# A change to a kernel

A Trainium2 kernel in raw Bass for eight cores. Each change is traced through the code before it is run; then its result is given, and at the end why.

## The inputs

From the reference program:

~~~python
D_MODEL = 1024
BATCH = 1
SEQ = 1024
DEPTH = 1
CHUNK = 64
RMS_EPS = 1e-6
LN_EPS = 1e-5
D_FF = 2816
DN_HEADS = 8
DN_DK = 128
DN_DV = 128
DN_CONV = 4
DN_QK = DN_HEADS * DN_DK
DN_V = DN_HEADS * DN_DV
GM_GROUPS = 8
GM_WIDTH = 1024
GM_CH = GM_WIDTH // GM_GROUPS
GM_CHUNK = 128
D_IN = 2 * DN_QK + 2 * DN_V + 2 * DN_HEADS + 2 * GM_WIDTH + 2 * D_MODEL
kernel_name = "hybrid_deltanet_gmlp_macaron"
_drawn_inputs = setup_inputs
def setup_inputs(seed: int = 0) -> dict:
    key = jax.random.key(seed)
    ks = iter(jax.random.split(key, 32))
    f32 = jnp.float32
    def dense(shape, fan_in):
        return jax.random.normal(next(ks), shape, f32) * (fan_in ** -0.5)
    def gain(shape):
        return 1.0 + 0.05 * jax.random.normal(next(ks), shape, f32)
    L = DEPTH
    x = jax.random.normal(next(ks), (BATCH, SEQ, D_MODEL), f32)
    ffn1_norm_w = gain((L, D_MODEL))
    ffn1_w_gate = dense((L, D_MODEL, D_FF), D_MODEL)
    ffn1_w_up = dense((L, D_MODEL, D_FF), D_MODEL)
    ffn1_w_down = dense((L, D_FF, D_MODEL), D_FF)
    mix_norm_w = gain((L, D_MODEL))
    w_in = dense((L, D_MODEL, D_IN), D_MODEL)
    dn_conv_w = dense((L, DN_CONV, 2 * DN_QK + DN_V), DN_CONV)
    dn_a_log = jnp.log(jax.random.uniform(next(ks), (L, DN_HEADS), f32, 1.0, 16.0))
    dt = jnp.exp(jax.random.uniform(next(ks), (L, DN_HEADS), f32, np.log(1e-3), np.log(1e-1)))
    dn_dt_bias = dt + jnp.log(-jnp.expm1(-dt))
    dn_out_norm_w = gain((L, DN_DV))
    dn_w_o = dense((L, DN_V, D_MODEL), DN_V)
    sgu_norm_w = gain((L, GM_WIDTH))
    sgu_norm_b = 0.02 * jax.random.normal(next(ks), (L, GM_WIDTH), f32)
    sgu_w_s = 0.5 * dense((L, GM_GROUPS, GM_CHUNK, GM_CHUNK), GM_CHUNK)
    sgu_b = gain((L, GM_GROUPS, GM_CHUNK))
    gmlp_w_o = dense((L, GM_WIDTH, D_MODEL), GM_WIDTH)
    w_out = dense((L, D_MODEL, D_MODEL), D_MODEL)
    ffn2_norm_w = gain((L, D_MODEL))
    ffn2_w_gate = dense((L, D_MODEL, D_FF), D_MODEL)
    ffn2_w_up = dense((L, D_MODEL, D_FF), D_MODEL)
    ffn2_w_down = dense((L, D_FF, D_MODEL), D_FF)
    final_norm_w = gain((D_MODEL,))
    return {"x": x, "ffn1_norm_w": ffn1_norm_w, "ffn1_w_gate": ffn1_w_gate, "ffn1_w_up": ffn1_w_up,
            "ffn1_w_down": ffn1_w_down, "mix_norm_w": mix_norm_w, "w_in": w_in, "dn_conv_w": dn_conv_w,
            "dn_a_log": dn_a_log, "dn_dt_bias": dn_dt_bias, "dn_out_norm_w": dn_out_norm_w,
            "dn_w_o": dn_w_o, "sgu_norm_w": sgu_norm_w, "sgu_norm_b": sgu_norm_b, "sgu_w_s": sgu_w_s,
            "sgu_b": sgu_b, "gmlp_w_o": gmlp_w_o, "w_out": w_out, "ffn2_norm_w": ffn2_norm_w,
            "ffn2_w_gate": ffn2_w_gate, "ffn2_w_up": ffn2_w_up, "ffn2_w_down": ffn2_w_down,
            "final_norm_w": final_norm_w}
def setup_inputs(seed=0):
    import zlib
    import numpy as np
    out = dict(_drawn_inputs(seed))
    spreads = {}
    factors = {'dn_out_norm_w': 3.534,
     'sgu_norm_w': 8.0,
     'sgu_norm_b': 32.94,
     'sgu_b': 3.664,
     'ffn2_norm_w': 3.222}
    for name, (base, spread) in spreads.items():
        noise = np.random.default_rng([zlib.crc32(name.encode()), seed]).standard_normal(out[name].shape)
        drawn = base * np.exp(spread * noise) if base else spread * noise
        out[name] = __import__('jax').numpy.asarray(drawn.astype(out[name].dtype))
    for name, factor in factors.items():
        out[name] = (out[name] * factor).astype(out[name].dtype)
    return out
~~~

## The kernel

This version passes the check below. Parts that the changes do not touch are left out, as marked.

~~~python
import concourse.bass as bass
import numpy as np
from concourse import mybir
from contextlib import ExitStack
P = 128
CORES = 8
SEQ = 1024
OWN = SEQ // CORES
HALVES = 2
HALF = SEQ // HALVES
D = 1024
DT = D // P
# ... lines 13 to 15 left out
HEADS = 8
TAPS = 4
C = 128
NCH = HALF // C
# ... lines 20 to 29 left out
LATE = 3
# ... lines 31 to 39 left out
STAGES = ("G", "tk", "kk", "KS") + tuple(f"{n}{l}" for l in range(1, 5) for n in ("xp", "up")) + (
    "x5", "u5", "x6", "u6", "TR", "Kv")
# ... lines 42 to 44 left out
class Unit:
    def __init__(self, kind, p, i, g, u, slots, kts):
        self.kind, self.p, self.i, self.g, self.u, self.slots, self.kts = kind, p, i, g, u, slots, kts
class Plan:
    def __init__(self):
        self.units, self.kts, self.at = [], [], {}
    def unit(self, kind, p=0, i=0, g=0, kts=()):
        n = len(self.kts)
        x = Unit(kind, p, i, g, len(self.units), list(range(n, n + len(kts))), list(kts))
        self.units.append(x)
        self.kts += [(x, s) for s in range(len(kts))]
        self.at[kind, p, i, g] = x
        return x
def make_plan():
    plan = Plan()
    ffn, kv = [], []
    for p in range(HALVES):
# ... lines 62 to 67 left out
        ffn.append(f)
        names = [("k", h) for h in range(HEADS)]
        names.insert(2, ("ab", 0))
        names += [("v", h) for h in range(HEADS if p == 0 else HEADS - LATE)]
        for kind, after in (("abT", 1), ("cum", 2)) + ((("xs", 1), ("xd", 3)) if p == 0 else ()):
# ... lines 73 to 75 left out
    def blocks(out, kind, n, slots=DT // KPS):
        for b in range(n):
            x = plan.unit(kind, 0, b, 0, [KPS] * slots)
            out += [(x, s) for s in range(slots)]
    def bare(out, kind):
        out += [(plan.unit(kind, 0, b), None) for b in range(NB)]
    mid += [(plan.unit("v", 1, hd, 0, [DT]), 0) for hd in range(HEADS - LATE, HEADS)]
# ... lines 83 to 94 left out
    def paired(out, kind):
        both = [plan.unit(kind, 0, b) for b in range(2)]
        per = DT // KPS // 2
        for part in range(2):
            for x in both:
                for s in range(part * per, part * per + per):
                    x.slots.append(len(plan.kts))
                    x.kts.append(KPS)
                    plan.kts.append((x, s))
                    out.append((x, s))
    paired(tail, "ya")
    paired(tail, "wo")
    paired(tail, "gu2")
    for b in range(2, GU2):
        x = plan.unit("gu2", 0, b, 0, [KPS] * (DT // KPS))
        tail += [(x, s) for s in range(DT // KPS)]
    blocks(tail, "dn2", NB, FT // KPS)
    return plan, ffn, kv, mid, tail
def cost(piece):
    u, s = piece
    return {"k": 4, "v": 4, "gate": 4, "up": 4, "down": 4, "q": 2}.get(u.kind, 1 if s is not None else 0.4)
def spread_over(pieces, chunks, stages, chunk_weights):
    places = [(c, s) for c in chunks for s in STAGES]
    weights = [w * stages.get(s[:2], 1) for w in chunk_weights for s in STAGES]
    out, done, took, reached = {}, 0, 0.0, 0.0
    scale = sum(map(cost, pieces)) / sum(weights)
    for place, w in zip(places, weights):
        reached += w * scale
        n = done
        while n < len(pieces) and (took + cost(pieces[n]) / 2 <= reached or place == places[-1]):
            took += cost(pieces[n])
# ... lines 126 to 138 stand in the diff
    first_wo, first_gu2 = U["wo", 0, 0, 0].slots[0], U["gu2", 0, 0, 0].slots[0]
    ctx = ExitStack()
    with ctx:
        KB = 1024
        here = [(nc.sbuf_base + 63) // 64 * 64]
        def region(size):
            at = here[0]
            here[0] += (size + 31) // 32 * 32
            return at
        def tile(name, shape, dt, at):
            return nc.alloc_sbuf_tensor_at(name, shape, dt, offset=at)
        def new(name, shape, dt=f32):
            return tile(name, shape, dt, region(int(np.prod(shape[1:])) * 4))
        XH_AT, XL_AT, HH_AT, HL_AT, H_AT, K_AT, V_AT = (region(16 * KB) for _ in range(7))
        half = [P, DT, HALF]
        xh, xl = tile("xh", half, f32r, XH_AT), tile("xl", half, f32r, XL_AT)
        hh, hl = tile("hh", half, f32r, HH_AT), tile("hl", half, f32r, HL_AT)
        h = tile("h", half, f32, H_AT)
        kf, vf = tile("kf", half, f32, K_AT), tile("vf", half, f32, V_AT)
        DN_AT = here[0]
        dn = {(n, g): new(f"dn_{n}{g}", [P, HG, w]) for n, w in (
            ("S", P), ("TT", P), ("Tf", 2 * B32), ("X", P), ("D", P), ("AT", P), ("Ktm", P), ("V", P), ("NT", P),
            ("TTc", B32), ("Tc", B32), ("Xc", B32), ("X6", 2 * B32)) for g in range(2)}
        DN_SIZE = here[0] - DN_AT
        bound, blocks = new("bound", [P, P]), new("blocks", [P, 6, B32])
# ... lines 164 to 169 left out
        def tail_tile(name, dt):
            e_at[0] += 4 * KB
            assert e_at[0] <= DN_AT + DN_SIZE
            return tile(name, [P, DT * P], dt, e_at[0] - 4 * KB)
        raws += [tail_tile(f"w_raw{s}", f32) for s in range(RAW_RING, RAW_RING + 2)]
        raws += [tile(f"w_raw{RAW_RING + 2 + j}", [P, DT * P], f32, at) for j, at in enumerate(
# ... lines 176 to 179 left out
        raws += [tile(f"w_raw{len(raws) + j}", [P, DT * P], f32, at + 4 * KB * (j % 4)) for j, at in enumerate(
# ... lines 181 to 199 left out
        for n in range(len(plan.kts)):
            b = raw_buffer(n)
            raw_of.append(b)
            seen[b] = seen.get(b, 0) + 1
            raw_fills.append(2 if b in RAW_YA else seen[b])
            raw_after.append(user.get(b))
# ... lines 206 to 217 left out
        lnb, la, ngb, eg, kd, gl = (new(n, [P, NCH * HEADS]) for n in ("lnb", "la", "ngb", "eg", "kd", "gl"))
# ... lines 219 to 222 left out
        assert here[0] <= nc.sbuf_usable_end, (here[0], nc.sbuf_usable_end)
# ... lines 224 to 255 left out
        bank = {(g, n): aux[2 * g + n][:, :].rearrange("p (h i) -> p h i", h=HG) for g in range(2) for n in range(2)}
# ... lines 257 to 268 left out
        setup, delta_zero, pad, masks_r = sem("setup"), sem("delta_zero"), sem("pad"), sem("masks_r")
# ... lines 270 to 273 left out
        l2 = {n: sem(f"l2_{n}") for n in ("sq", "sum", "ln", "inv", "used")}
        ab = {n: sem(f"ab_{n}") for n in ("z", "act", "dve", "cols", "gv", "gact")}
        ds = {n: sem(f"dn_{n}") for n in (
            "G", "D", "tk", "Kd", "kk", "NT", "L0", "TT", "T", "qk", "AT", "qS", "qd", "tv", "V",
            "KS", "eKS", "Rr", "xp", "X", "up", "x5", "X5", "u5", "T5", "x6", "X6", "u6", "T6", "TR", "vn", "o", "Kv",
# ... lines 279 to 286 left out
        for units in kv:
            for u in units:
                if u.kind in ("k", "v"):
                    conv_index[u] = len(conv_index)
        for u, _s in mid:
# ... lines 292 to 298 left out
        late = {u for u, _s in mid if u in conv_index}
        Q_SILU = conv_index[U["q", 1, 0, 0]]
        def bank_read(u):
# ... lines 302 to 316 left out
            if k == "qs":
                return l2["used"], L2_Q + u.i + 1
# ... lines 319 to 327 left out
        def cols(t, g, c):
            o = (c % NCH) * HEADS + HG * g
            return bc_row(t[:, o:o + HG], P)
        def head_col(t, g, c, hd):
            o = (c % NCH) * HEADS + HG * g + hd
            return t[:, o:o + 1]
        def heads(g):
            return slice(HG * g, HG * g + HG)
        def own_chunk(c):
            return slice((c % NCH) * C, (c % NCH) * C + C)
        LAST = 2 * NCH - 1
        V_LATER = (NCH, LAST)
        lane = slice(LANE_A, LANE_A + HEADS)
        def l2_batch(p, b):
            return [(p * HEADS + hd, hd) for hd in range(HG * b, HG * b + HG)]
        def by_pool(n):
            return plan.kts[n][0].kind in ("k", "ab", "v")
        def lo_done(n):
            return w_ready_pool if by_pool(n) else w_ready, sum(by_pool(m) == by_pool(n) for m in range(n + 1) if not plain(m))
        def hi_done(n):
            return w_hi_done, sum(not plain(m) for m in range(n + 1))
        def released(use):
            n, role = use
            return slot_used(n) if role == "split" or plain(n) else lo_done(n)
        def slot_used(n):
            u, s = plan.kts[n]
            if s == len(u.slots) - 1:
# ... lines 355 to 362 stand in the diff
        h2_flips = {(U["wo", 0, 1, 0], 2): 0, (U["gu2", 0, 0, 0], 1): 1}
        hidden_after = {(U["gu2", 0, b + 1, 0], 3): b for b in range(1, GU2 - 1)}
        hidden_after[U["gu2", 0, 2, 0], 1] = 0
        hidden_after[U["dn2", 0, 0, 0], 3] = GU2 - 1
        def hidden_bank(b):
            return bank[b // 2 % 2, b % 2][:, 0:2, :]
        def split_lead(n):
            return SPLIT_RING - 1 if first_mid <= n < first_wo else SPLIT_RING if n < first_mid else SPLIT_RING_E
        def slot_source(n):
            u, s = plan.kts[n]
            if u.kind == "down":
                t0 = sum(FF_GROUPS[:u.g])
                return w_down1[u.i][:, t0:t0 + u.kts[0], :].rearrange("p k m -> p (k m)")
            t = {"gate": w_gate1, "up": w_up1, "q": w_q, "k": w_k, "v": w_v}.get(u.kind)
            if t is not None:
                return t[u.i].rearrange("p k m -> p (k m)")
            if u.kind == "ab":
                return w_ba.rearrange("p k m -> p (k m)")
            if u.kind in PROJ:
                return w_mix[PROJ.index(u.kind) * NB + u.i, s]
            return {"yb": w_yb, "ya": w_ya, "wo": w_out, "gu2": w_gu2, "dn2": w_dn2}[u.kind][u.i, s]
        def slot_width(n):
            u, s = plan.kts[n]
            if u.kind == "ab":
                return DT * AB
# ... lines 388 to 390 left out
        def _(sp):
# ... lines 392 to 395 left out
            for n in range(1, len(plan.kts)):
                b, before = raw_of[n], raw_after[n]
                if before is not None:
                    sp.wait_ge(*released(before))
                if n == first_tail:
                    sp.wait_ge(acc_done, U["v", 1, HEADS - 1, 0].u + 1)
                if n >= first_gu2 and b >= RAW_RING and before is None:
# ... lines 403 to 417 left out
        def _(pool):
# ... lines 419 to 432 left out
            for n in filter(by_pool, range(len(plan.kts))):
                u = plan.kts[n][0]
                if u is U["ab", 0, 0, 0]:
# ... lines 436 to 442 left out
                for at in range(0, w, BLK // 2):
                    part = slice(at, at + BLK // 2)
                    last = tt(los[b][:, part], raws[r][:, part], his[b][:, part].bitcast(f32), ALU.subtract)
                last.then_inc(w_ready_pool, 1)
                if u is U["k", 0, 3, 0]:
# ... lines 448 to 465 left out
        def _(act):
            A = nc.scalar.activation
            done = [0]
            def splits(through):
                while done[0] <= min(through, len(plan.kts) - 1):
                    n = done[0]
                    done[0] += 1
                    if plain(n):
                        continue
                    w, b, r = slot_width(n), split_of[n], raw_of[n]
                    act.wait_ge(w_loaded[r], 16 * raw_fills[n])
                    for use in split_after[n]:
                        act.wait_ge(*released(use))
                    A(his[b][:, 0:w], raws[r][:, 0:w], ACT.Copy).then_inc(w_hi_done, 1)
            def ahead(n):
                splits(n + split_lead(n))
# ... lines 482 to 485 left out
            def root(i, source, ready=None):
                act.wait_ge(*(ready or (nm["sums"], (i + 1) // 2 + 1)))
                A(col[i][:, 0:NCH], source[:, 0:NCH], ACT.Sqrt, bias=consts[:, 0:1], scale=1.0 / D).then_inc(nm["root"], 1)
# ... lines 489 to 491 left out
            def ffn_piece(u):
                ahead(u.slots[0])
                if u.kind == "gate":
                    act.wait_ge(ff["gate"], ffi(u) + 1)
                    A(gate_s[:, :], gate_s[:, :], ACT.Silu).then_inc(ff["silu"], 1)
                elif u.kind == "up":
                    act.wait_ge(ff["prod"], ffi(u) + 1)
                    A(hh[:, u.i - sum(FF_GROUPS[:u.g]), :], up_s[:, :], ACT.Copy).then_inc(ff["hi"], 1)
                elif u.g == len(FF_GROUPS) - 1:
                    i = 2 * u.p + 1
                    act.wait_ge(ff["down"], dni(u) + 1)
                    A(xh[:, u.i, :], h[:, u.i, :], ACT.Copy, scale=vecs[:, V_NM + u.i:V_NM + u.i + 1]).then_inc(nm["hi"], 1)
                    square(i, u.i)
            def l2_inverse(batch):
                for e, j in batch:
                    act.wait_ge(l2["sum"], e + 1)
                    A(aux[j % HG][:, :], aux[j % HG][:, :], ACT.Ln, bias=consts[:, 2:3]).then_inc(l2["ln"], 1)
                for e, j in batch:
                    act.wait_ge(l2["ln"], e + 1)
                    A(aux[j % HG][:, :], aux[j % HG][:, :], ACT.Exp, scale=-0.5).then_inc(l2["inv"], 1)
            def l2_square(e, t, w):
                act.wait_ge(cv["silu"], conv_index[w] + 1)
                if e >= 2:
                    act.wait_ge(l2["sum"], e - 1)
                A((gate_s, up_s)[e % 2][:, :], t, ACT.Square).then_inc(l2["sq"], 1)
            def beta_decay(p):
                act.wait_ge(ab["z"], p + 1)
                A(ab_y[0:AB, :], ab_z[0:AB, :], ACT.Copy).then_inc(ab["act"], 1)
                A(ab_t[0:AB, :], ab_z[0:AB, :], ACT.Abs, bias=vecs[0:AB, V_DT:V_DT + 1]).then_inc(ab["act"], 1)
                A(a_rate[lane, 0:1], vecs[lane, V_AL:V_AL + 1], ACT.Exp).then_inc(ab["act"], 1)
                act.wait_ge(ab["act"], 5 * p + 2)
                A(ab_t[0:AB, :], ab_t[0:AB, :], ACT.Exp, scale=-1.0).then_inc(ab["act"], 1)
                act.wait_ge(ab["act"], 5 * p + 4)
                A(ab_t[0:AB, :], ab_t[0:AB, :], ACT.Ln, bias=consts[0:AB, 4:5]).then_inc(ab["act"], 1)
            def kv_pieces(p):
                for u in kv[p]:
                    at = u.kind, u.i
                    a = acc[u.u % NACC]
                    if at == ("k", 1):
                        root(2 * p + 1, aux[0])
                    if u.kind == "ab":
                        broadcast(2 * p + 1, aux[0])
                    if u.kind == "xs":
                        root(2, a, (acc_done, u.u + 1))
                    if u.kind == "xd":
                        broadcast(2, a, (acc_done, u.u + 1))
                    if u.kind == "cum":
                        act.wait_ge(ab["gv"], 2 * p + 2)
                        A(eg[:, :], a[:, 0:NCH * HEADS], ACT.Exp).then_inc(ab["gact"], 1)
                        A(gl[:, :], a[:, NCH * HEADS:2 * NCH * HEADS], ACT.Exp).then_inc(ab["gact"], 1)
                        A(kd[:, :], kd[:, :], ACT.Exp).then_inc(ab["gact"], 1)
# ... lines 543 to 555 stand in the diff
                        act.wait_ge(cv["done"], conv_index[w] + 1)
                        t = {"k": kf, "v": vf}[w.kind][:, w.i, :]
                        A(t, t, ACT.Silu).then_inc(cv["silu"], 1)
                        if w.kind == "k" and w.i < HG:
                            l2_square(p * HEADS + w.i, kf[:, w.i, :], w)
                    if u.kind == "k" and u.i >= HG + 2:
                        l2_square(p * HEADS + u.i - 2, kf[:, u.i - 2, :], U["k", p, u.i - 2, 0])
                    if at == ("k", 3):
                        beta_decay(p)
                    if at == ("k", 5):
                        l2_inverse(l2_batch(p, 0))
                    if at == ("v", 4 - 2 * p):
                        l2_inverse(l2_batch(p, 1))
                        if p:
                            for k in range(DT):
                                A(xn[:, k, 0:XN], h[:, k, HALF - XN:HALF], ACT.Copy, scale=vecs[:, V_NM + k:V_NM + k + 1])\
                                    .then_inc(pr["xn"], 1)
            def stage(c, s):
                for g in range(2):
                    B = lambda n: dn[n, g][:, :, :]
                    if s == "G":
                        act.wait_ge(ds["G"], dv(c, g))
                        if c:
                            act.wait_ge(ds["NT"], dv(c - 1, g))
                        for hd in range(HG):
                            last = A(dn["D", g][:, hd, :], bank[g, 1][:, hd, :], ACT.Exp, bias=head_col(ngb, g, c, hd))
# ... lines 582 to 605 left out
                    elif s == "x6":
                        act.wait_ge(ds["x6"], dv(c, g))
# ... lines 608 to 615 left out
            def mid_piece(u, s):
                if s is not None:
                    ahead(u.slots[s])
                    if s < len(u.slots) - 1:
                        return
                rc = col[3][:, NCH - 1:NCH]
                o = slice(BLK * u.i, BLK * u.i + BLK)
                if u.kind in PROJ:
                    act.wait_ge(acc_done, u.u + 1)
                    dst = {"gv": gv, "gu": gu, "go": go, "ga": ga, "gb": gb}[u.kind]
                    f = {"gv": ACT.Gelu, "gu": ACT.Gelu, "go": ACT.Silu}.get(u.kind, ACT.Sigmoid)
# ... lines 627 to 630 left out
                elif u.kind == "q" and u.i % HG == HG - 1:
# ... lines 632 to 636 left out
                    A(q_sq[b][:, :], t, ACT.Square).then_inc(l2["sq"], 1)
                elif u.kind == "qs" and u.i == NB - 1:
                    for b in range(NB):
                        t = acc[U["qs", 0, b, 0].u % NACC]
                        act.wait_ge(acc_done, U["qs", 0, b, 0].u + 1)
                        A(t[:, :], t[:, :], ACT.Ln, bias=consts[:, 2:3]).then_inc(l2["ln"], 1)
                    for b in range(NB):
                        t = acc[U["qs", 0, b, 0].u % NACC]
                        act.wait_ge(l2["ln"], L2_Q + b + 1)
                        A(t[:, :], t[:, :], ACT.Exp, scale=-0.5, bias=consts[:, 3:4]).then_inc(l2["inv"], 1)
# ... lines 647 to 659 left out
            splits(0)
# ... lines 661 to 663 left out
            for k in range(DT):
# ... lines 665 to 667 left out
                splits(START_SPLITS[k])
            splits(3)
            for u in ffn[0]:
                if u.u == 0:
                    root(0, aux[0])
                    ahead(u.slots[0])
                    broadcast(0, aux[0])
                ffn_piece(u)
            kv_pieces(0)
            for c in range(NCH):
                for s in STAGES:
                    stage(c, s)
                    for u, _s in fill[c, s]:
                        ffn_piece(u)
            kv_pieces(1)
            for c in range(NCH, 2 * NCH):
                for s in STAGES:
                    stage(c, s)
                    for u, part in fill[c, s]:
# ... lines 687 to 704 left out
            def tail_piece(u, s):
                ahead(u.slots[s])
                last = s == len(u.slots) - 1
# ... lines 708 to 749 left out
        def _(dve):
# ... lines 751 to 753 left out
            def splits(through):
                while done[0] <= min(through, len(plan.kts) - 1):
                    n = done[0]
                    done[0] += 1
                    if plain(n) or by_pool(n):
                        continue
                    w, b, r = slot_width(n), split_of[n], raw_of[n]
                    dve.wait_ge(*hi_done(n))
                    TT(los[b][:, 0:w], raws[r][:, 0:w], his[b][:, 0:w].bitcast(f32), sub).then_inc(w_ready, 1)
            def ahead(n):
                splits(n + split_lead(n))
# ... lines 765 to 776 left out
            def inverse(i):
                dve.wait_ge(nm["root"], i + 1)
                nc.vector.reciprocal(col[i][:, 0:NCH], col[i][:, 0:NCH]).then_inc(nm["inv"], 1)
                dve.wait_ge(nm["inv"], i + 1)
                TT(total[:, :].rearrange("p (c i) -> p c i", c=NCH), bc_mid(ident[:, :], NCH), bc_row(col[i][:, 0:NCH], P), mult)\
# ... lines 782 to 789 left out
            def ffn_piece(u):
                hidden_low()
                a = acc[u.u % NACC]
                i = 2 * u.p
                if u.kind == "gate":
                    if u.i == 0:
                        dve.wait_ge(nm["rstd"], i + 1)
                    dve.wait_ge(acc_done, u.u + 1)
                    TT(gate_s[:, :], a[:, :], rstd[0][:, :], mult).then_inc(ff["gate"], 1)
                elif u.kind == "up":
                    dve.wait_ge(acc_done, u.u + 1)
                    if ffi(u):
                        dve.wait_ge(ff["ready"], ffi(u))
                    TT(up_s[:, :], a[:, :], rstd[0][:, :], mult).then_inc(ff["up"], 1)
                    dve.wait_ge(ff["up"], ffi(u) + 1)
                    dve.wait_ge(ff["silu"], ffi(u) + 1)
                    TT(up_s[:, :], gate_s[:, :], up_s[:, :], mult).then_inc(ff["prod"], 1)
                    hidden.append(u)
                else:
                    last = u.g == len(FF_GROUPS) - 1
                    if last and u.i == 0:
                        zero_total(i + 1)
                    dve.wait_ge(acc_done, u.u + 1)
                    STT(h[:, u.i, :], a[:, :], 0.5, h[:, u.i, :], mult, add).then_inc(ff["down"], 1)
                    if last:
                        dve.wait_ge(ff["down"], dni(u) + 1)
                        low(i + 1, u.i, V_NM)
                        add_square(i + 1, u.i)
                ahead(u.slots[0])
# ... lines 819 to 823 left out
            def conv(u):
                row = {"q": 0, "k": HEADS, "v": 2 * HEADS}[u.kind] + u.i
                a = acc[u.u % NACC]
                n = HALF - (OWN0 if u.kind == "q" else 0)
                dst = {"k": kf, "v": vf, "q": qf}[u.kind][:, u.i, :]
                kept = None if u.kind == "q" else halo[:, row - HEADS, 0:TAPS - 1]
                dve.wait_ge(acc_done, u.u + 1)
                if conv_index[u]:
                    dve.wait_ge(cv["done"], conv_index[u])
                src = conv_late if u in late else conv_in
                if u.kind == "q":
                    TT(src[:, 0:XN], a[:, 0:XN], rstd[1][:, HALF - XN:], mult).then_inc(cv["in"], 1)
                else:
                    if u.p:
                        dve.wait_ge(pad, 2 + row - HEADS + 1)
                        TT(src[:, 0:TAPS - 1], kept, ones[:, 0:TAPS - 1], mult).then_inc(pad, 1)
                    else:
                        TT(kept, a[:, n - TAPS + 1:n], rstd[1][:, n - TAPS + 1:n], mult).then_inc(pad, 1)
                    TT(src[:, TAPS - 1:TAPS - 1 + n], a[:, :], rstd[1][:, :], mult).then_inc(cv["in"], 1)
                    if u.p:
                        dve.wait_ge(pad, 2 + 2 * HEADS + row - HEADS + 1)
                dve.wait_ge(cv["in"], conv_index[u] + 1)
                tap = V_CW + row * TAPS
                part = a[:, 0:n]
                step(TS(part, src[:, TAPS - 1:TAPS - 1 + n], vecs[:, tap + TAPS - 1:tap + TAPS], None, mult))
                for j in range(TAPS - 2, 0, -1):
                    step(STT(part, src[:, j:j + n], vecs[:, tap + j:tap + j + 1], part, mult, add))
                STT(dst, src[:, 0:n], vecs[:, tap:tap + 1], part, mult, add).then_inc(cv["done"], 1)
            def l2_scale(batch, t):
                for e, j in batch:
                    dve.wait_ge(l2["inv"], e + 1)
                    TT(t(j), t(j), aux[j % HG][:, :], mult).then_inc(l2["used"], 1)
            def kv_pieces(p):
                if p == 0:
                    nc.vector.memset(conv_in[:, 0:TAPS - 1], 0.0).then_inc(pad, 1)
                    nc.vector.memset(la[:, :], 0.0).then_inc(pad, 1)
                    dve.wait_ge(pad, 2)
                for u in kv[p]:
                    at = u.kind, u.i
                    a = acc[u.u % NACC]
                    if at == ("k", 1):
                        inverse(2 * p + 1)
                    if u.kind == "xs":
                        inverse(2)
                    if u.kind == "abT":
                        dve.wait_ge(acc_done, u.u + 1)
                        t = a[:, 0:NCH * AB].rearrange("p (c x) -> p c x", c=NCH)
                        for dst, lanes in ((lnb, slice(0, HEADS)), (la, lane)):
                            nc.vector.tensor_copy(dst[:, :].rearrange("p (c h) -> p c h", c=NCH), t[:, :, lanes])\
                                .then_inc(ab["cols"], 1)
                    if u.kind == "cum":
                        dve.wait_ge(acc_done, u.u + 1)
                        dve.wait_ge(ab["cols"], 2 * p + 2)
                        TT(ngb[:, :], lnb[:, :], a[:, 0:NCH * HEADS], sub).then_inc(ab["gv"], 1)
                        dve.wait_ge(ab["gv"], 2 * p + 1)
                        TT(kd[:, :], a[:, NCH * HEADS:2 * NCH * HEADS], ngb[:, :], add).then_inc(ab["gv"], 1)
# ... lines 880 to 894 stand in the diff
                        dve.wait_ge(ab["act"], 5 * p + 5)
                        TS(ab_y[lane, :], ab_z[lane, :], vecs[lane, V_DT:V_DT + 1], 0.0, add, ALU.max).then_inc(ab["dve"], 1)
                        TS(ab_y[0:HEADS, :], ab_z[0:HEADS, :], 0.0, None, ALU.min).then_inc(ab["dve"], 1)
                        dve.wait_ge(ab["dve"], 5 * p + 1)
                        TT(ab_y[lane, :], ab_y[lane, :], ab_t[lane, :], add).then_inc(ab["dve"], 1)
                        dve.wait_ge(ab["dve"], 5 * p + 2)
                        TT(ab_y[0:HEADS, :], ab_y[0:HEADS, :], ab_t[0:HEADS, :], sub).then_inc(ab["dve"], 1)
                        dve.wait_ge(ab["dve"], 5 * p + 3)
# ... lines 903 to 909 stand in the diff
            def flat(t):
                return t[:, :, :].rearrange("p h i -> p (h i)")
            def stage(c, s):
                both = [(g, lambda n, g=g: dn[n, g][:, :, :]) for g in range(2)]
                if s == "tk":
                    if c % NCH == 0:
                        dve.wait_ge(ab["gact"], 3 * (c // NCH) + 3)
                        last_v = HEADS - 1 - (LATE if c else 0)
                        dve.wait_ge(cv["done"], conv_index[U["v", c // NCH, last_v, 0]] + 1)
                        if c == 0:
                            dve.wait_ge(pad, 2 + 2 * HEADS)
                    for g, B in both:
                        dve.wait_ge(ds["tk"], dv(c, g))
                        TT(B("Ktm"), bank[g, 0], cols(kd, g, c), mult).then_inc(ds["Kd"], 1)
                elif s == "kk":
                    for g, B in both:
                        dve.wait_ge(ds["D"], dv(c, g))
                        dve.wait_ge(ds["kk"], dv(c, g))
                        TT(B("NT"), bank[g, 1], B("D"), mult).then_inc(ds["NT"], 1)
                    if c == LAST:
                        for g, B in both:
                            dve.wait_ge(ds["qk"], g + 1)
                            TT(B("AT"), bank[g, 0], B("D"), mult).then_inc(ds["AT"], 1)
                    for g, B in both:
                        dve.wait_ge(ds["NT"], dv(c, g))
# ... lines 935 to 952 left out
                elif s == "x6":
# ... lines 954 to 978 left out
            def mid_piece(u, s):
                if u in late:
                    conv(u)
                if s is not None:
                    ahead(u.slots[s])
                    if s < len(u.slots) - 1:
# ... lines 985 to 988 left out
                if u.kind == "qs" and u.i == NB - 1:
                    for b in range(NB):
                        t = qf[:, heads(b), :].rearrange("p h i -> p (h i)")
                        dve.wait_ge(l2["inv"], L2_Q + b + 1)
                        TT(t, t, acc[U["qs", 0, b, 0].u % NACC][:, :], mult).then_inc(l2["used"], 1)
# ... lines 994 to 1028 left out
            splits(0)
            for k in range(DT):
                low(0, k, V_N1)
            for k in range(DT):
                add_square(0, k, first_sq[k % 2])
                splits(START_SPLITS[k])
            dve.wait_ge(cst_in, 80)
            for u in ffn[0]:
                if u.u == 0:
                    inverse(0)
                    splits(3)
                ffn_piece(u)
# ... lines 1041 to 1045 left out
            for c in range(NCH):
                for s in STAGES:
                    stage(c, s)
                    for u, _s in fill[c, s]:
                        ffn_piece(u)
            hidden_low()
            kv_pieces(1)
            for c in range(NCH, 2 * NCH):
                for s in STAGES:
                    stage(c, s)
                    for u, part in fill[c, s]:
# ... lines 1057 to 1082 left out
            def tail_piece(u, s):
                ahead(u.slots[s])
                last = s == len(u.slots) - 1
# ... lines 1086 to 1135 left out
        def _(pe):
            MM = nc.tensor.matmul
            def bank_free(u):
                if u.u >= NACC:
                    pe.wait_ge(*bank_read(plan.units[u.u - NACC]))
            def features(u, a, z_, ready=None):
                n = u.slots[0]
# ... lines 1143 to 1150 left out
                for k in range(kt):
                    if ready is not None:
# ... lines 1153 to 1157 left out
            def positions(u, s, a, z_, ready=None):
                n = u.slots[s]
# ... lines 1160 to 1165 left out
                for j in range(KPS):
                    k = s * KPS + j
                    if ready is not None:
                        for rs, rv in ready(k):
                            pe.wait_ge(rs, rv)
                    first, end = k == 0, s == len(u.slots) - 1 and j == KPS - 1
# ... lines 1172 to 1174 left out
                last.then_inc(acc_done if s == len(u.slots) - 1 else w_used, 1)
            def query(u):
                n = u.slots[0]
# ... lines 1178 to 1185 left out
            def plain_positions(u, s, a, ready=None):
                n = u.slots[s]
# ... lines 1188 to 1191 left out
                for j in range(KPS):
                    k = s * KPS + j
                    if ready is not None:
                        pe.wait_ge(*ready(k))
                    end = s == len(u.slots) - 1 and j == KPS - 1
                    last = MM(acc[u.u % NACC][:, :], a(k), w[:, j, :], start=k == 0, stop=end)
                last.then_inc(acc_done if s == len(u.slots) - 1 else w_used, 1)
            def carry():
                pe.sem_inc(carrier, 1)
            def sums(i, t, unit_done=None):
                pe.wait_ge(nm["added"], DT * i + DT)
                for c in range(NCH):
                    last = MM(t[:, c:c + 1], total[:, c * P:c * P + P], ones[:, 0:1], start=True, stop=True)
                last.then_inc(nm["sums"] if unit_done is None else unit_done, 1)
            def spread(i, t, unit_done=None):
                pe.wait_ge(nm["diag"], i + 1)
                MM(t[:, :], ones[:, :], total[:, :], start=True, stop=True)\
                    .then_inc(nm["bc"] if unit_done is None else unit_done, 1)
            def ffn_piece(u):
                if u.kind in ("gate", "up"):
                    features(u, xh, xl, ready=(nm["ready"], DT * 2 * u.p) if u.kind == "gate" and u.i == 0 else None)
                    if u.u in (1, 2):
                        (sums if u.u == 1 else spread)(0, aux[0])
                else:
                    t0 = u.p * FT + sum(FF_GROUPS[:u.g])
                    features(u, hh, hl, ready=(ff["ready"], t0) if u.i == 0 else None)
            def l2_sum(e, j):
                pe.wait_ge(l2["sq"], e + 1)
                MM(aux[j % HG][:, :], ones[:, :], (gate_s, up_s)[e % 2][:, :], start=True, stop=True).then_inc(l2["sum"], 1)
            def kv_pieces(p):
                if p:
                    pe.wait_ge(ds["S"], 2 * NCH)
                for u in kv[p]:
                    at = u.kind, u.i
                    a = acc[u.u % NACC]
                    if u.slots:
                        features(u, xh, xl, ready=(nm["ready"], DT * (2 * p + 1)) if at == ("k", 0) else None)
                    else:
                        bank_free(u)
                    if at == ("k", 0):
                        sums(2 * p + 1, aux[0])
                    if at == ("k", 1):
                        spread(2 * p + 1, aux[0])
                    if u.kind == "k" and 2 <= u.i < 2 + HG:
                        if u.i == 2:
                            pe.wait_ge(nm["rstd"], 2 * p + 1 + 1)
                        l2_sum(*l2_batch(p, 0)[u.i - 2])
                    if u.kind == "abT":
                        pe.wait_ge(ab["dve"], 5 * p + 5)
                        for c in range(NCH):
                            last = nc.tensor.transpose(a[:, AB * c:AB * c + AB], ab_y[0:AB, c * P:c * P + P],
                                                       ident[0:AB, 0:AB])
                        last.then_inc(acc_done, 1)
                    if u.kind == "cum":
                        pe.wait_ge(ab["cols"], 2 * p + 2)
                        for j, t in enumerate((upper, ones)):
                            o = j * NCH * HEADS
                            last = MM(a[:, o:o + NCH * HEADS], t[:, :], la[:, :], start=True, stop=True)
                        last.then_inc(acc_done, 1)
                    if at in (("v", 1), ("v", 3 - p)):
                        for j in (0, 1) if u.i == 1 else (2, 3):
                            pe.wait_ge(l2["used"], p * HEADS + j + 1)
                            l2_sum(*l2_batch(p, 1)[j])
                    if u.kind == "xs":
                        sums(2, a, acc_done)
                    if u.kind == "xd":
                        spread(2, a, acc_done)
            def values(c, g):
                for hd in range(HG):
                    last = nc.tensor.transpose(bank[g, 1][:, hd, :], vf[:, HG * g + hd, own_chunk(c)], ident[:, :])
                last.then_inc(ds["tv"], 1)
# ... lines 1263 to 1270 stand in the diff
                    pe.wait_ge(cv["silu"], conv_index[U["v", c // NCH, HEADS - 1, 0]] + 1)
                for g in range(2):
                    B = lambda n: dn[n, g]
                    if s == "G":
                        MM(bank[g, 1], ident_r[:, :], bc_mid(bound_r[:, :], HG), start=True, stop=False)
                        for hd in range(HG):
                            last = MM(bank[g, 1][:, hd, :], head_col(la, g, c, hd).to_broadcast([P, P]), upper[:, :],
                                      start=False, stop=hd == HG - 1)
                        last.then_inc(ds["G"], 1)
                    elif s == "tk":
                        if c:
                            pe.wait_ge(ds["S"], dv(c - 1, g))
                        for hd in range(HG):
                            last = nc.tensor.transpose(bank[g, 0][:, hd, :], k_(g, hd), ident[:, :])
                        last.then_inc(ds["tk"], 1)
                    elif s == "kk":
                        pe.wait_ge(ds["D"], dv(c, g))
                        for hd in range(HG):
                            last = MM(bank[g, 1][:, hd, :], k_(g, hd), k_(g, hd), start=True, stop=True)
                        last.then_inc(ds["kk"], 1)
                        if c == LAST:
                            pe.wait_ge(l2["used"], L2_Q + NB)
                            pe.wait_ge(ds["Kd"], dv(c, g))
                            for hd in range(HG):
                                last = MM(bank[g, 0][:, hd, :], k_(g, hd), qf[:, HG * g + hd, :], start=True, stop=True)
# ... lines 1296 to 1353 left out
                    elif s == "x6":
# ... lines 1355 to 1361 left out
                        last.then_inc(ds["x6"], 1)
# ... lines 1363 to 1388 left out
            def mid_piece(u, s):
# ... lines 1390 to 1396 left out
                elif u.kind == "qs":
                    bank_free(u)
                    pe.wait_ge(l2["sq"], L2_Q + u.i + 1)
# ... lines 1400 to 1432 left out
                for j in range(2):
                    last = nc.tensor.transpose(hidden_bank(b)[:, j, :], hid[b % 2][:, j * P:j * P + P], ident[:, :])
                last.then_inc(tl["hidT"], 1)
            def tail_piece(u, s):
                if (u, s) in hidden_after:
                    hidden_flip(hidden_after[u, s])
                first = u.i == 0
                if u.kind == "ya":
                    plain_positions(u, s, lambda k: of[:, k, :], ready=(lambda k: (tl["of"], k // HG + 1)) if first else None)
                elif u.kind == "wo":
                    plain_positions(u, s, lambda k: mf[:, k, :], ready=(lambda k: (tl["mf"], k // HG + 1)) if first else None)
                elif u.kind == "gu2":
                    positions(u, s, lambda k: x2h[:, k, :], lambda k: x2l[:, k, :],
                              ready=(lambda k: [(tl["x2l"], k + 1)]) if first else None)
                else:
                    positions(u, s, lambda k: hh2[:, k, :], lambda k: hl2[:, k, :],
                              ready=(lambda k: [(tl["hl"], k // 2 + 1)]) if first else None)
                if (u, s) in o_flips:
                    flip(on, 0, o_flips[u, s], tl["on"], tl["oT"])
                if (u, s) in m_flips:
                    flip(gb, 1, m_flips[u, s], tl["m"], tl["mT"])
                if (u, s) in h2_flips:
                    flip(h2, 0, h2_flips[u, s], tl["h2"], tl["h2T"])
            pe.wait_ge(setup, 6)
            for u in ffn[0]:
                ffn_piece(u)
            pe.wait_ge(cst_in, 80)
            kv_pieces(0)
            ffn_piece(ffn[1][0])
            for c in range(NCH):
                for s in STAGES:
                    stage(c, s)
                    for u, _s in fill[c, s]:
                        if u is not ffn[1][0]:
                            ffn_piece(u)
            kv_pieces(1)
            mid_piece(*mid[0])
            for c in range(NCH, 2 * NCH):
                for s in STAGES:
                    stage(c, s)
                    for u, part in fill[c, s]:
                        if (u, part) != mid[0]:
                            mid_piece(u, part)
            for u, part in kept[:-1]:
                mid_piece(u, part)
            flip(on, 0, 0, tl["on"], tl["oT"])
            mid_piece(*kept[-1])
            for u, s in tail:
                tail_piece(u, s)
def _masks():
    i = np.arange(P)
    later = (i[None, :] >= i[:, None]).astype(np.float32)
    bound = np.where(later > 0, 0.0, -1e30).astype(np.float32)
    r, c = (i % B32)[:, None], np.arange(B32)[None, :]
    def level(l):
        return (r >> (l + 1) == c >> (l + 1)) & ((r >> l) & 1 == 1) & ((c >> l) & 1 == 0)
    up = (r >> 1 == c >> 1) & (r & 1 == 0) & (c & 1 == 1)
    blocks = np.concatenate([(r == c)] + [up] + [level(l) for l in range(1, 5)], axis=1).astype(np.float32)
    blocks = np.pad(blocks, ((0, 0), (0, 2 * P - blocks.shape[1]))).reshape(P, 2, P)
    return np.ascontiguousarray(np.concatenate([np.stack([np.eye(P, dtype=np.float32), later, bound], axis=1), blocks],
                                               axis=1))
def _tiles(w):
    k, n = w.shape
# ... lines 1496 to 1500 left out
def kernel(**inputs):
# ... lines 1502 to 1506 left out
    for at, name in ((V_N1, "ffn1_norm_w"), (V_NM, "mix_norm_w"), (V_N2, "ffn2_norm_w")):
        vec[:, at:at + DT] = col(a[name][0])
# ... lines 1509 to 1546 left out
~~~

## The check

Each version is built for the chip and then run in the instruction-level simulator with its race detector on. The run must end, and the outputs must be finite and agree with the reference within bounds. A version can fail by a data race, a semaphore race, a deadlock, NaN or inf, wrong values, a read of memory that it has not written, or a refusal by the build. The simulator fills memory that was never written with NaN and refuses most reads of bytes that still belong to an earlier tile.

## Change 1, to the kernel above

~~~diff
--- before.py
+++ after.py
@@ -126,13 +126,25 @@
             n += 1
         out[place], done = pieces[done:n], n
     return out
+def beside_chunks(units):
+    out, n = {}, 0
+    for c in range(NCH):
+        for s in STAGES:
+            if c == 0:
+                take = {"G": 2, "tk": 0, "x6": 0}.get(s, 1)
+            else:
+                take = 0 if s == "G" else 1
+            out[c, s] = [(u, 0) for u in units[n:n + take]]
+            n += take
+    assert n == len(units)
+    return out
 def build(nc, x, vec, cst, w_gate1, w_up1, w_down1, w_q, w_k, w_v, w_ba, w_mix, w_yb, w_ya, w_out, w_gu2, w_dn2,
           w_s, rows, out):
     f32, f32r = mybir.dt.float32, mybir.dt.float32r
     ALU, ACT = mybir.AluOpType, mybir.ActivationFunctionType
     AX = mybir.AxisListType
     plan, ffn, kv, mid, tail = make_plan()
-    fill = spread_over([(u, 0) for u in ffn[1]], range(NCH), {}, [1] * NCH)
+    fill = beside_chunks(ffn[1])
     fill.update(spread_over(mid[:-KEPT], range(NCH, 2 * NCH), SLOW, CHUNK_WEIGHTS))
     U, kept = plan.at, mid[-KEPT:]
     first_mid, first_tail = mid[0][0].slots[0], tail[0][0].slots[0]
@@ -355,8 +367,10 @@
                 return acc_done, u.u + 1
             return w_used, sum(t < len(v.slots) - 1 for v, t in plan.kts[:n + 1])
         def evacuated(p, u):
-            if u.kind == "k" and u.i < 2:
+            if (u.kind == "k" and u.i < 2) or (p == 0 and u.kind == "v" and u.i == HEADS - 2):
                 return []
+            if p == 0 and u.kind == "v" and u.i == HEADS - 1:
+                return [U["v", 0, HEADS - 2, 0], u]
             return [U["k", p, 0, 0], U["k", p, 1, 0], u] if u.kind == "ab" else [u]
         o_flips = {(U["ya", 0, 0, 0], 0): 1}
         m_flips = {(U["ya", 0, 1, 0], 2): 0, (U["wo", 0, 0, 0], 1): 1}
@@ -543,13 +557,13 @@
                     if at == ("v", 2 - p):
                         for hd in (HG + 2, HG + 3):
                             l2_square(p * HEADS + hd, kf[:, hd, :], U["k", p, hd, 0])
-                    if u.slots:
-                        ahead(u.slots[0])
                     if p == 0 and at == ("v", HEADS - 1):
                         act.wait_ge(acc_done, u.u + 1)
                         for k in range(DT):
                             act.wait_ge(x_in[1][k // (DT // 2)], 16)
                             A(xh[:, k, :], h[:, k, :], ACT.Copy, scale=vecs[:, V_N1 + k:V_N1 + k + 1]).then_inc(nm["hi"], 1)
+                    if u.slots:
+                        ahead(u.slots[0])
                     for w in evacuated(p, u):
                         if w not in conv_index:
                             continue
@@ -880,15 +894,19 @@
                     if u.kind == "ab":
                         dve.wait_ge(nm["rstd"], 2 * p + 1 + 1)
                     if at == ("v", HEADS - 1) and p == 0:
+                        conv(U["v", 0, HEADS - 2, 0])
                         for k in range(DT):
                             low(2, k, V_N1)
-                    for w in evacuated(p, u):
+                        splits(u.slots[0] + split_lead(u.slots[0]) - 1)
+                        l2_scale(l2_batch(p, 1), lambda j: kf[:, j, :])
+                        conv(u)
+                    for w in evacuated(p, u) if p or at != ("v", HEADS - 1) else []:
                         if w.kind == "ab":
                             dve.wait_ge(acc_done, w.u + 1)
                             TT(ab_z[0:AB, :], acc[w.u % NACC][0:AB, :], rstd[1][0:AB, :], mult).then_inc(ab["z"], 1)
                         elif w in conv_index:
                             conv(w)
-                    if u.slots:
+                    if u.slots and (p or at != ("v", HEADS - 2)):
                         ahead(u.slots[0])
                     if at == ("k", 5):
                         dve.wait_ge(ab["z"], p + 1)
@@ -903,7 +921,7 @@
                         TS(ab_y[lane, :], ab_y[lane, :], a_rate[lane, 0:1], -1.0, mult, mult).then_inc(ab["dve"], 1)
                     if at == ("k", 7):
                         l2_scale(l2_batch(p, 0), lambda j: kf[:, j, :])
-                    if at == ("v", 6 if p == 0 else HEADS - LATE - 1):
+                    if p and at == ("v", HEADS - LATE - 1):
                         l2_scale(l2_batch(p, 1), lambda j: kf[:, j, :])
             def block_mask(n, part=slice(0, P)):
                 return blocks[part, n, :].unsqueeze(1).to_broadcast([part.stop - part.start, HG, B32])
@@ -1263,8 +1281,9 @@
             def stage(c, s):
                 t = own_chunk(c)
                 k_ = lambda g, hd: kf[:, HG * g + hd, t]
+                if s == "tk" and c % NCH == 0:
+                    pe.wait_ge(l2["used"], HEADS * (c // NCH + 1))
                 if s == "G" and c % NCH == 0:
-                    pe.wait_ge(l2["used"], HEADS * (c // NCH + 1))
                     pe.wait_ge(delta_zero, 6)
                     pe.wait_ge(masks_r, 2)
                 if s == ("u5" if c in V_LATER else "KS") and c % NCH == 0:
~~~

### Trace

1. The diff, in order.
 - `beside_chunks` replaces `spread_over` for `ffn[1]`. It sets which FFN units follow each of the 18 stages of chunks 0 to 3.
 - `evacuated`: for p = 0, v6 is drained at v7 rather than at v6. This concerns acc banks, `cv["done"]` and `cv["silu"]`.
 - ACT `kv_pieces`: `ahead` moves behind the writes of `xh`.
 - DVE `kv_pieces`, at v7 of p = 0: conv(v6), eight `low(2, k)`, a shortened `splits`, `l2_scale` of batch 1, conv(v7). The `ahead` at v6 is dropped.
 - DVE: the old `l2_scale` at v6 is removed for p = 0.
 - PE `stage`: `pe.wait_ge(l2["used"], ...)` moves from stage G to stage tk.

2. Does the assertion of `beside_chunks` hold? STAGES has 4 + 8 + 6 = 18 names. Chunk 0 takes 2 at G, 0 at tk, 0 at x6 and 1 at each of the other 15, which is 17. Chunks 1 to 3 take 17 each, and the sum is 68. `ffn[1]` has 22 gate and 22 up units, plus 8 down units per group. `hh` has 8 slots, so 22 tiles need at least three groups, and three give 44 + 24 = 68. FF_GROUPS is left out, but the count agrees with three groups.

3. Does the PE's early piece still match the fill? The PE runs `ffn_piece(ffn[1][0])` before the chunks and skips it by `if u is not ffn[1][0]`. Chunk 0, stage G holds units 0 and 1, so the PE issues unit 1 there. ACT and DVE take both after their own stage G. Order within each unit kind is preserved.

4. Can deferring v6 deadlock? `conv_index` keeps v6 before v7. DVE runs conv(v6) and then conv(v7), and each waits for `cv["done"]` of the one before. ACT applies Silu to `[v6, v7]` in the same order. `conv(v6)` needs `acc_done` of v6, which the PE raises without any help from v6's drain. v7 uses the next unit's bank. With four aux banks NACC is at most 4, and the unit that reuses v6's bank comes after v7 unless NACC is 1, which `acc[u.u % NACC]` together with the split l2 query banks rules out. No cycle arises here.

5. Does the ACT `ahead` behind the wait for `acc_done` of v7 starve v7? The high part of v7's slot was split by the `ahead` of earlier units, whose lead is SPLIT_RING. The start runs `splits(3)`, and `split_lead` uses SPLIT_RING - 1 as a nonzero lead, so the ring holds several slots. v7's own matmuls therefore have their weights. `xh` is rewritten only after `acc_done` of v7, the last reader of half 0. DVE's `low(2, k)` follows ACT's values. This closes.

6. DVE at v7 runs `splits(u.slots[0] + split_lead(u.slots[0]) - 1)`. That reaches slot v7 + SPLIT_RING - 1, and with a ring of at least 2 it includes slot v7 + 1, which belongs to `ffn[1][0]`. So the low part of that unit's weights is signalled before `l2_scale` starts.

7. What does `l2_scale(l2_batch(p, 1), ...)` read? The batch is j = 4, 5, 6, 7, and `TT(t(j), t(j), aux[j % HG][:, :], mult).then_inc(l2["used"], 1)` reads aux[0], aux[1], aux[2] and aux[3]. For p = 0, `l2["used"]` goes from 4 to 8.

8. What does the PE write in stage G? `MM(bank[g, 1], ident_r[:, :], ...)`, with `bank[g, n] = aux[2 * g + n]`, writes aux[1] for g = 0 and aux[3] for g = 1. Before the change the PE waited for `l2["used"]` >= 8 at G of chunk 0. Now that wait stands only at `s == "tk"`, which is issued after G. Stage G retains `delta_zero` >= 6 and `masks_r` >= 2, names that belong to setup.

9. Is there another path from DVE's reads for j = 5 and j = 7 to the PE's G write? Candidates before G of chunk 0:
 - `kv_pieces(0)` on the PE: its `l2["used"]` waits are `p * HEADS + j + 1` for j = 0..3, at most 4, which is batch 0 only.
 - `ffn_piece(ffn[1][0])`: it waits for `nm["ready"]` from base 16, which the eight `low(2, k)` satisfy, and those stand before `l2_scale` on DVE.
 - Its weights are ready before `l2_scale`, by step 6.
 - Its bank wait is on the unit NACC earlier. With NACC = 4 and the plan's order that is about v4, whose conv precedes `l2_scale`. Even a wait on conv(v6) would precede it.
 - ACT's splits: ACT does not wait for `l2["used"]` in the printed lines of this span, and its Silu of v7 follows `ahead`.
 conv(v7) is the first printed DVE signal after `l2_scale`, and the PE waits for its Silu only at stage KS. No edge orders the read before the write.

10. Can the two really meet? DVE performs four 512-column fp32 multiplies after `low` and `splits`. The PE meanwhile has the three-product FFN unit and then G. The timing may favour DVE, but `l2["inv"]`, the split waits and Pool's pace can change that, and time is no order. The write and the read fall on the same bank and all four quadrants. The Trainium skill's PSUM page says two engines on one bank and quadrant collide and asks for a semaphore guard by bank.

11. Chunk 4 as a second place. For p = 1, `l2_scale` of batch 1 stands at v4, the last unit of `kv[1]`, after conv(v4) and `ahead`. The PE finishes v4's features, runs `mid_piece(*mid[0])`, and goes to G of chunk 4. The wait for 16 is now at tk. `mid[0]`'s weights are split within the lead taken by `ahead` at v4, and its bank wait concerns a unit several back, with an earlier conv. The same unordered pair on aux[1] and aux[3] appears, this time with no `low` between.

12. Stage tk writes `bank[g, 0]`, aux[0] and aux[2], and reads `kf`. The moved wait covers those, so the fault is limited to `bank[g, 1]` in stage G. If G overwrote first, `kf` would be scaled by wrong numbers, but the unordered access comes first.

13. Weighing: the fill, the deferred conv and the split order hold. The moved wait leaves PE writes of aux[1] and aux[3] unordered against DVE's reads, at chunks 0 and 4. The expected first failure is a race report in PSUM; the remaining doubt lies in left-out lines that might carry an edge.

Verdict before the run: it fails with a data race (chance of passing: 7 in 100).

### Result

The version failed with a data race.

~~~text
PsumBankConflict: PSUM bank conflict (core 0): PE WRITE(aux1) and the earlier DVE READ(aux1) both use PSUM bank 5, partitions 0-31, and nothing orders them: the earlier instruction is DVE instruction #340 and engine PE is only synchronized with DVE instructions through #337.
Prior Instruction I-3612 : DVE TensorTensor wait:S[l2_inv]>=6 out=[dt.float32@kf_54_set+2560:[[4096, 128], [1, 512]]] in=[dt.float32@kf_54_set+2560:[[4096, 128], [1, 512]], dt.float32@aux1_set:[[512, 128], [1, 512]]] op=AluOpType.mult  update:S[l2_used]++1
Current Instruction I-7859 :  PE Matmult wait:S[masks_r]>=2 out=[dt.float32@aux1_set:[[512, 128], [1, 512]]] in=[dt.float32r@bound_r_84_set:[[128, 128], [0, 4], [1, 128]], dt.float32r@ident_r_85_set:[[128, 128], [1, 128]]] start_tensor_calc=True stop_tensor_calc=False tile_size=(128, 128) tile_position=(0, 0) 
~~~

## Trying a fix

Steps 8 to 11 found it: PE's G matmul into aux1 waits `masks_r` >= 2, while DVE #340 (`l2_inv` >= 6) reads aux1. G needs `l2["used"]` counts 6 and 8 for aux1 and aux3, plus 8 at chunk 4. Waits per g keep the early start.

~~~diff
--- before.py
+++ after.py
@@ -1292,4 +1292,6 @@
                     B = lambda n: dn[n, g]
                     if s == "G":
+                        if c % NCH == 0:
+                            pe.wait_ge(l2["used"], HEADS * (c // NCH) + HG + 2 * g + 2)
                         MM(bank[g, 1], ident_r[:, :], bc_mid(bound_r[:, :], HG), start=True, stop=False)
                         for hd in range(HG):
~~~

With four heads per group, j = 5 raises the count to 6 and j = 7 to 8, with 8 more at chunk 4, so each G write follows its bank's last read. Stage tk keeps its full wait. DVE reaches `l2_scale` without needing G, so no cycle appears. The remaining risk is another fault hidden by this one, in the new fill or the deferred v6, whose buffers partly rest on left-out lines; the traced edges there favour a pass. Chance of passing: 85 in 100.

The patched version passed the check.

The run confirms that the per-group waits order G's writes; the patched version was not run on a chip. The patch cures the fault. "Waits per g keep the early start" is too strong: G's first write now waits for 6 (14 at chunk 4), and only group 0's G can precede the scalings of j = 6 and 7. The wait left at tk is now redundant. No run tested the chunk 4 count alone.

## Why change 1 failed

The deciding rule is on the Trainium skill's PSUM page: two engines on one bank and quadrant need an order. That page gives a collision error and mostly wrong data for colliding readers, so a chip is harmed whenever the accesses overlap; if the write lands first, `l2_scale` reads G's values instead. Whether the timing meets was not run. Before the change, the wait for all of the half's `l2["used"]` increments stood ahead of G's first write and protected both banks.

The trace in hindsight. The forecast was right, and by the real cause. Steps 8 and 9 decided it and hold: G's retained waits concern setup, and the other PE waits were traced to events before `l2_scale`.

The result settles step 13's doubt about left-out edges for aux[1] at chunk 0. Step 2 rested on the left-out `FF_GROUPS`; the kernel was built, so the assertion held. Steps 4 and 9 used a value of NACC that is not printed. The second place, chunk 4 in step 11, was not reported in the failing version; the patched version asks there for 14 before aux[1] is written and for 16 before aux[3].

To carry over. When a semaphore wait is moved to a later stage of the PE's stream, list each PSUM bank that the stages in between write, and check that some other wait orders every other engine's earlier read or write of each bank before them. Do the same for the SBUF data that those stages read.
